# A change to a kernel

A Trainium2 kernel in raw Bass. Each change is traced through the code before it is run; then its result is given, and at the end why.

## The inputs

From the reference program:

~~~python
D_MODEL = 1024
BATCH = 1
SEQ = 1024
DEPTH = 1
D_MIX = D_MODEL
D_POOL = D_MIX // 2
POOL_WINDOWS = (2, 4, 8, 16)
N_POOL_GROUPS = len(POOL_WINDOWS)
POOL_GROUP = D_POOL // N_POOL_GROUPS
HEAD_DIM = 64
D_ATTN = D_MIX - D_POOL
N_HEADS = D_ATTN // HEAD_DIM
N_KV_HEADS = 2
GQA_GROUP = N_HEADS // N_KV_HEADS
D_KV = N_KV_HEADS * HEAD_DIM
WINDOW = 128
BLOCK = 128
IN_WIDTHS = (D_POOL, D_POOL, D_ATTN, D_KV, D_KV, D_ATTN)
D_IN = sum(IN_WIDTHS)
EPS = 1e-6
NEG_INF = -1e30
CHUNK = 64
Q_BLOCK = 128
H_FOX = 8
H_CHK = 8
W_FOX = H_FOX * HEAD_DIM
W_CHK = H_CHK * HEAD_DIM
LEFT_CHUNKS = 8
MAX_REL = 128
N_REL = 2 * MAX_REL + 1
N_BRANCH = 2
D_FF = 4 * D_MODEL
NEG = -1e30
N_IN = 3 * W_FOX + H_FOX + 3 * W_CHK + N_BRANCH * D_MODEL
SPLITS = tuple(np.cumsum([W_FOX, W_FOX, W_FOX, H_FOX, W_CHK, W_CHK, W_CHK]).tolist())
_drawn_inputs = setup_inputs
def setup_inputs(seed=0):
    out = dict(first_inputs(seed))
    for name, value in second_inputs(seed + 1).items():
        if name != "x":
            out[name + "_2"] = value
    return out
def setup_inputs(seed=0):
    import zlib
    import numpy as np
    out = dict(_drawn_inputs(seed))
    spreads = {}
    factors = {'attn_sinks': 5.432,
     'norm1_2': 8.0,
     'rel_bias_2': 3.264,
     'norm2_2': 3.597,
     'final_norm_2': 2.673}
    for name, (base, spread) in spreads.items():
        noise = np.random.default_rng([zlib.crc32(name.encode()), seed]).standard_normal(out[name].shape)
        drawn = base * np.exp(spread * noise) if base else spread * noise
        out[name] = __import__('jax').numpy.asarray(drawn.astype(out[name].dtype))
    for name, factor in factors.items():
        out[name] = (out[name] * factor).astype(out[name].dtype)
    return out
~~~

## The kernel

This version passes the check below. Parts that the changes do not touch are left out, as marked.

~~~python
import concourse.bass as bass
from concourse import mybir
from contextlib import ExitStack
F32 = mybir.dt.float32
F32R = mybir.dt.float32r
ALU = mybir.AluOpType
ACT = mybir.ActivationFunctionType
EPS = 1e-6
NEG = -1e30
BIG = 3.0e38
H = 512
ROUNDS = 4
# ... lines 13 to 22 stand in the diff
    def __init__(self, plan, engine, name, urgency, unit=1, slack=0):
        self.engine, self.name, self.urgency, self.unit = engine, name, urgency, unit
        self.slack = slack
        self.steps = []
        self.sem = plan.scope.enter_context(plan.nc.semaphore(name))
        plan.streams.append(self)
    def __call__(self, cost, emit, *after):
        flat, todo = [], list(after)
        while todo:
            a = todo.pop(0)
            if isinstance(a, (list, tuple)):
                todo = list(a) + todo
            elif a is not None:
                flat.append(a)
        s = Step(self, self.unit * (len(self.steps) + 1), cost, emit, flat)
        self.steps.append(s)
        return s
class Plan:
# ... lines 41 to 43 left out
    def merge(self):
        steps = [s for st in self.streams for s in st.steps]
        for s in steps:
            s.late = s.urgency
        best = None
        for n in range(ROUNDS):
            queues = self.forward(n > 0)
            end = max(s.done for s in steps if s.stream.unit == 1)
            if best is None or end < best[0]:
# ... lines 53 to 55 left out
    def backward(self, queues, end):
        users = {}
        last = {}
        for e, q in queues.items():
            for i, s in enumerate(q):
                users.setdefault(s, [])
                if i + 1 < len(q) and e == "tensor":
                    users[s].append((q[i + 1], 0))
                elif s.value < s.stream.unit * len(s.stream.steps):
                    users[s].append((s.stream.steps[s.value // s.stream.unit], 0))
                for d in s.after:
                    users.setdefault(d, []).append((s, delay(d.stream.engine, e) + s.stream.slack))
        for s in sorted(users, key=lambda s: -s.begin):
            done = min([u.late - gap for u, gap in users[s]], default=end)
            s.late = done - (s.cost + 2500 if s.stream.unit == 16 else s.cost)
    def forward(self, ranked):
        queues = {e: [] for e in ("tensor", "vector", "scalar", "gpsimd", "sync")}
        free = dict.fromkeys(queues, 0.0)
        by = {e: [s for s in self.streams if s.engine == e] for e in queues}
        at = {s.name: 0 for s in self.streams}
        wire = port = 0.0
        left = sum(len(s.steps) for s in self.streams)
        for s in self.streams:
            for st in s.steps:
                st.begin = st.done = None
        while left:
            best = None
            for e, streams in by.items():
                mine = None
                for s in streams:
                    i = at[s.name]
# ... lines 87 to 93 stand in the diff
                        t = max(t, d.done + delay(d.stream.engine, e) + s.slack)
                    if st.shared:
                        t = max(t, port - 130)
                    rank = st.late if ranked else st.urgency
                    if mine is None or (t, rank) < mine[:2]:
                        mine = (t, rank, s.name, st, s)
                if mine and (best is None or mine[0] < best[0]):
                    best = (mine[0], e, mine[3], mine[4])
            if best is None:
                stuck = [(s.name, at[s.name], [(d.stream.name, d.value) for d in s.steps[at[s.name]].after
                                               if d.done is None])
                         for s in self.streams if at[s.name] < len(s.steps)]
                raise ValueError("no step can begin: %r" % stuck[:12])
            t, e, st, s = best
            st.begin = t
            if st.shared:
                port = t + st.cost
            if s.unit == 16:
                wire = max(wire, t + 1600) + st.cost
                st.done = wire + 900
                free[e] = t + 430
            else:
                st.done = t + st.cost
                free[e] = st.done
            at[s.name] += 1
            queues[e].append(st)
            left -= 1
        return queues
    def emit(self, engine, queue):
        seen = {}
        for st in queue:
            for d in st.after:
                if seen.get(d.stream.name, 0) < d.value:
                    engine.wait_ge(d.stream.sem, d.value)
                    seen[d.stream.name] = d.value
            st.emit(engine).then_inc(st.stream.sem, st.stream.unit)
def delay(source, sink):
    return 260 if sink == "tensor" else 200 if source == "tensor" or source == sink else 140
class Ring:
    def __init__(self, n):
        self.n, self.next, self.users = n, 0, [[] for _ in range(n)]
    def take(self):
        i = self.next % self.n
        self.next += 1
        old, self.users[i] = self.users[i], []
        return i, old
    def free(self, i, *steps):
        self.users[i] = [s for s in steps if s is not None]
# ... lines 142 to 145 left out
def act(n):
    return 95 + 0.83 * n
def dve_shared(n):
    return Shared(75 + 1.04 * n)
# ... lines 150 to 155 left out
def two_block_kernel(nc, xt, w1, wo1, w2, wfa, wba, wbb, wo2, wup, wdn, poolw, vec, alibi, relb,
# ... lines 157 to 159 left out
    oad = nc.dram_tensor("oa_scratch", (4, 128, 1024), F32, kind="Internal").ap()
    obd = nc.dram_tensor("ob_scratch", (4, 128, 1024), F32, kind="Internal").ap()
    gd = nc.dram_tensor("gate_scratch", (16, 128, 1024), F32, kind="Internal").ap()
    cd = nc.dram_tensor("c_scratch", (64, 128), F32, kind="Internal").ap()
    x2d = nc.dram_tensor("x2_scratch", (2, 128, 8, H), F32, kind="Internal").ap()
    fd = nc.dram_tensor("f_scratch", (7, 128, 14, H), F32, kind="Internal").ap()
    fsd = nc.dram_tensor("fs_scratch", (2, 128, 4, H), F32, kind="Internal").ap()
    with ExitStack() as scope:
# ... lines 168 to 170 left out
        def region(*groups):
            size = 0
            for g in groups:
                with ExitStack() as st:
                    total = 0
                    for name, shape, dt in g:
# ... lines 177 to 180 left out
                        named[name] = sb(st, name, shape, dt)
                size = max(size, total)
            sb(scope, "hold_%d" % len(holds), [128, size // 4], F32)
            holds.append(size)
# ... lines 185 to 188 left out
        region([("Hh", [128, 2, 8, H], F32R)])
        region([("Hl", [128, 2, 8, H], F32R)])
        Hh, Hl = named["Hh"], named["Hl"]
        Wh = sb(scope, "Wh", [128, 2, 1024], F32R)
        Wl = sb(scope, "Wl", [128, 2, 1024], F32R)
        Wr = sb(scope, "Wr", [128, 3, 1024])
        region([("xa", [128, 2, 8, H], F32)],
# ... lines 196 to 226 left out
        T = named
        xa, C, y, xb, xe = T["xa"], T["C"], T["y"], T["xb"], T["xe"]
        acc, hb = T["acc"], T["hb"]
        def ps(name):
            return scope.enter_context(nc.psum_tensor(name, [128, H], F32))
# ... lines 232 to 251 left out
        a_w = Stream(P, "scalar", "act_weights", 5)
# ... lines 253 to 261 left out
        v_w = Stream(P, "vector", "dve_weights", 5)
# ... lines 263 to 265 left out
        d_w = [Stream(P, "sync", "dma_w%d" % i, 2, 16) for i in range(3)]
        d_x = [Stream(P, "sync", "dma_x%d" % i, 1, 16) for i in range(8)]
# ... lines 268 to 271 left out
        def dma(stream, dst, src, kb, *after):
            return stream(kb * 1024 / 360.0, lambda e: e.dma_start(dst, src), *after)
        def once(name, dst, src, kb, *after, urgency=1):
            return dma(Stream(P, "sync", name, urgency, 16), dst, src, kb, *after)
        raw_ring, w_ring = Ring(3), Ring(2)
        on_pool = [False]
        def split(src, dst_hi, dst_lo, waits, *loads_after, rows=1):
            r, old = raw_ring.take()
            dst = Wr[:, r, :] if rows == 1 else Wr[:, r, :].rearrange("p (n c) -> p n c", n=rows)
            ld = dma(d_w[r], dst, src, 512, old, *loads_after)
            hi = a_w(act(1024), lambda e: e.copy(dst_hi, Wr[:, r, :]), ld, waits)
            sub = g_w if on_pool[0] else v_w
            lo = sub(pool2(1024) if on_pool[0] else dve_shared(1024), lambda e: e.tensor_tensor(
                dst_lo, Wr[:, r, :], dst_hi.bitcast(F32), ALU.subtract), hi, waits)
            raw_ring.free(r, hi, lo)
            return hi, lo
        def weights(src, rows=1):
            w, old = w_ring.take()
            hi, lo = split(src, Wh[:, w, :], Wl[:, w, :], old, rows=rows)
            return w, hi, lo
        def mm_group(out_ap, terms, waits, cost):
            n = len(terms)
            last = None
            for i in range(0, n, 4):
                part = terms[i:i + 4]
                def emit(e, part=part, i=i):
                    for j, (st, mv, _) in enumerate(part):
                        m = e.matmul(out_ap, st, mv, start=(i + j == 0), stop=(i + j == n - 1))
                    return m
                need = [s for t in part for s in t[2]]
                last = pe(cost * len(part), emit, waits if i == 0 else None, need)
            return last
        def product(wslot, hi, lo, kcount, koff, mh, ml, ready, n=H):
            d, old = d_ring.take()
            wh = lambda k: Wh[:, wslot, (koff + k) * 128:(koff + k + 1) * 128]
            wl = lambda k: Wl[:, wslot, (koff + k) * 128:(koff + k + 1) * 128]
            ks = k_order if kcount == 8 else range(kcount)
            terms = [(wh(k), mh(k), ready(k)[0:1] + [hi]) for k in ks]
            terms += [(wh(k), ml(k), ready(k)) for k in ks]
            terms += [(wl(k), mh(k), [lo]) for k in ks]
            return d, mm_group(DB[d][:, 0:n], terms, old, 227 * n // H)
        k_order = list(range(8))
        h_ready = [[None] * 8 for _ in range(2)]
        h_users = [None, None]
        def proj(job, half):
            w, hi, lo = job
            d, t = product(w, hi, lo, 8, 0, lambda k: Hh[:, half, k, :], lambda k: Hl[:, half, k, :],
                           lambda k: h_ready[half][k])
# ... lines 320 to 322 left out
        def flush():
            while later:
                later.pop(0)[1]()
        def run_jobs(order, evac):
            for src, key, halves in order:
                job = weights(src)
                for half in halves:
                    d, t = proj(job, half)
                    w_ring.free(job[0], t)
                    for x in later:
                        x[0] -= 1
                    while later and later[0][0] <= 0:
                        later.pop(0)[1]()
                    f = evac(key, half, d, t)
                    if f:
                        later.append(list(f))
        def split_to(hi_ap, lo_ap, src, n, waits, after, pool_lo):
            hi = a_norm(act(n), lambda e: e.copy(hi_ap, src), after, waits)
            lo = (g_w if pool_lo else v_nlo)(pool2(n) if pool_lo else dve_shared(n), lambda e: e.tensor_tensor(
                lo_ap, src, hi_ap.bitcast(F32), ALU.subtract), hi, after)
            return hi, lo
        c_ld = once("dma_cst", cst[:, :], consts[:, 0:256], 128, urgency=0)
# ... lines 345 to 351 stand in the diff
        vt_free = [warm]
        s_ring.free(0, warm)
        mhalf = g_n(300, lambda e: e.memset(sm[:, 12:16], -0.5))
        ms_t = sb(scope, "ms_t", [128, 8])
        rs_t = sb(scope, "rs_t", [128, 8])
        acc_free = [[], []]
        hb_ring = Ring(3)
        every = slice(0, H)
        def squares(half, k, src, ready, cs=every, add=None):
            part, x, n = acc[:, half, cs], src[:, half, k, cs], cs.stop - cs.start
            if k == 0:
                s = a_sq(act(n), lambda e: e.activation(part, x, ACT.Square), ready, acc_free[half])
            else:
                i, old = hb_ring.take()
                s = a_sq(act(n), lambda e: e.activation(hb[:, i, cs], x, ACT.Square), ready, old)
                s = (add or v_sq)((pool2 if add else dve_shared)(n), lambda e: e.tensor_tensor(
                    part, part, hb[:, i, cs], ALU.add), s, acc_free[half])
                hb_ring.free(i, s)
            acc_free[half] = [s]
        def rstd(half, cs=every, bank=PV, old=None, extra=None):
            old = pv_ring.take()[1] if old is None else old
# ... lines 373 to 379 left out
            a = pe_norm((b1 - b0) * 112 + 350, sums, acc_free[half], old, c_ld)
# ... lines 381 to 391 left out
            return f
        def to_h(half, k, src, gcol, rs, waits):
            i, old = hb_ring.take()
            a = v_norm(dve(H) + 50, lambda e: e.scalar_tensor_tensor(
                hb[:, i, :], src[:, half, k, :], vc[:, gcol + k:gcol + k + 1], PV[:, :], ALU.mult, ALU.mult),
                rs, old, norm_in, loaded)
            hi = a_norm(act(H), lambda e: e.copy(Hh[:, half, k, :], hb[:, i, :]), a, waits)
            lo = v_nlo(dve_shared(H), lambda e: e.tensor_tensor(Hl[:, half, k, :], hb[:, i, :],
                                                          Hh[:, half, k, :].bitcast(F32), ALU.subtract), hi, waits)
            hb_ring.free(i, hi, lo)
            h_ready[half][k] = [hi, lo]
            return a, lo
        norm_in = []
        xl = [[None] * 4 for _ in range(2)]
        d_x[0].urgency = 0
        for i in range(3):
            d_w[i].urgency = 2 * i + 1
# ... lines 409 to 416 stand in the diff
        v_x = [Stream(P, "vector", "dve_x%d" % i, 4 * i) for i in range(2)]
        hb_ring = Ring(2)
        for half in range(2):
# ... lines 420 to 429 stand in the diff
            rs = rstd(half)
            rsb_ready[half] = a_norm(act(H), lambda e, half=half: e.copy(rsb[:, half, :], PV[:, :]), rs)
            pv_ring.free(0, rsb_ready[half])
        norm1_end = [lo] + rsb_ready
        v_sq.urgency = 0
        hb_ring = Ring(4)
        def scaled(half, d, t):
            return v_ev(dve(H), lambda e: e.tensor_tensor(DB[d][:, :], DB[d][:, :], rsb[:, half, :], ALU.mult), t,
                        rsb_ready[half])
        def cols(half):
            return slice(half * H, half * H + H)
        def q_evac(QQ, half, d, t, waits):
            cs, bank = cols(half), DB[d]
            h0 = a_ev(act(H), lambda e: e.activation(QQ(0)[0:64, cs], bank[0:64, :], ACT.Copy, scale=0.125), t, waits)
            h1 = a_ev(act(H), lambda e: e.activation(QQ(1)[64:128, cs], bank[64:128, :], ACT.Copy, scale=0.125), t)
            l0 = v_ev(dve(H), lambda e: e.scalar_tensor_tensor(
                QQ(0)[64:128, cs], bank[0:64, :], 0.125, QQ(0)[0:64, cs].bitcast(F32), ALU.mult, ALU.subtract), h1)
            l1 = v_ev(dve(H), lambda e: e.scalar_tensor_tensor(
                QQ(1)[0:64, cs], bank[64:128, :], 0.125, QQ(1)[64:128, cs].bitcast(F32), ALU.mult, ALU.subtract), h1)
            d_ring.free(d, l1)
            return [h1, l1]
        def k_evac(K, kset, half, d, t, waits):
            cs, bank = cols(half), DB[d]
            r = [slice(0, 64), slice(64, 128)]
            for h in range(2):
                hi = a_ev(act(H), lambda e, h=h: e.copy(K[r[h], h, 0, cs], bank[r[h], :]), t, waits)
            ends = [hi]
            for h in range(2):
                lo = v_ev(dve(H), lambda e, h=h: e.tensor_tensor(
                    K[r[h], h, 1, cs], bank[r[h], :], K[r[h], h, 0, cs].bitcast(F32), ALU.subtract), hi)
                ends.append(lo)
                ends.append(dma(d_k[kset][half][h], K[r[1 - h], h, :, cs].bitcast(F32), K[r[h], h, :, cs].bitcast(F32),
# ... lines 462 to 464 left out
        def v_copy(d, t, scale=None):
            if scale is not None:
                a = v_ev(dve(H), lambda e: e.tensor_tensor(vt[:, :], DB[d][:, :], rsb[:, scale, :], ALU.mult), t,
                         rsb_ready[scale], vt_free[0])
            else:
                a = a_ev(act(H), lambda e: e.copy(vt[:, :], DB[d][:, :]), t, vt_free[0])
            d_ring.free(d, a)
            return a
        def v_evac(V, half, ready, waits):
            d, old = d_ring.take()
# ... lines 475 to 482 left out
            hi = a_ev(act(H), lambda e: e.copy(dst[:, :, :, 0:64], src), t, waits)
            lo = v_ev(dve(H), lambda e: e.tensor_tensor(dst[:, :, :, 64:128], src,
                                                        dst[:, :, :, 0:64].bitcast(F32), ALU.subtract), hi, waits)
# ... lines 486 to 488 left out
        al = once("dma_alibi", alb[:, :, :], alibi, 1024, xl[1][3])
# ... lines 490 to 495 left out
        def swa_front(qt, b):
# ... lines 497 to 499 left out
            si, sold = s_ring.take()
            pi, pold = spr.take()
# ... lines 502 to 504 left out
            def qk(e):
                for hh in range(2):
                    o = S[si][:, hh * 256 + lo_col:hh * 256 + 256]
                    q = QQs[:, qt % 3, hh, b * 128:b * 128 + 128]
                    ks = slice(b * 128 + 128 - n, b * 128 + 128)
                    e.matmul(o, q, Ks[:, g, 0, ks], start=True, stop=False)
                    m = e.matmul(o, q, Ks[:, g, 1, ks], start=False, stop=True)
# ... lines 512 to 521 left out
            for hh in range(2):
                ex = a_exp(act_exp(n), lambda e, hh=hh: e.activation(
                    SPv[:, hh, lo_col:256], SPv[:, hh, lo_col:256], ACT.Exp, bias=nm[:, hh:hh + 1], scale=-1.0,
# ... lines 525 to 528 left out
            nr = [v_nrm(dve2(n), lambda e: e.tensor_scalar(
                      SPv[:, 0, lo_col:256], SPv[:, 0, lo_col:256], ri[:, 0:1], None, ALU.mult), rc),
                  a_nrm(act(n) + 60, lambda e: e.activation(
                      SPv[:, 1, lo_col:256], SPv[:, 1, lo_col:256], ACT.Copy, scale=ri[:, 1:2]), rc)]
            return (qt, b, pi, nr)
        def swa_back(row):
# ... lines 535 to 537 left out
            ti, told = t_ring.take()
            xi, xold = ptr.take()
# ... lines 540 to 550 left out
            hi = a_pt(act(n), lambda e: e.copy(ph[:, lo_col:H], TB[ti][:, lo_col:H]), t, xold, norm1_end)
            lo = v_pt(dve(n), lambda e: e.tensor_tensor(pl[:, lo_col:H], TB[ti][:, lo_col:H],
                                                        ph[:, lo_col:H].bitcast(F32), ALU.subtract), hi, xold)
            t_ring.free(ti, lo)
            _, pvold = pv_ring.take()
            def pv(e):
                todo = [(kb, p) for kb in kbs for p in (ph, pl)]
                for i, (kb, p) in enumerate(todo):
# ... lines 559 to 563 left out
            for hh in range(2):
                ct = C[hh * 64:hh * 64 + 64, half, 4 + qt, (b % 4) * 128:(b % 4) * 128 + 128]
                c = a_o(act(128), lambda e, hh=hh, ct=ct: e.copy(ct, PV[64:128, hh * 128:hh * 128 + 128]), p, norm1_end)
# ... lines 567 to 578 left out
        def silu2(d, t):
            i, old = tg_ring.take()
            a = a_ev(act(H), lambda e: e.activation(tg[:, i, :], DB[d][:, :], ACT.Tanh, scale=0.5), t, old)
# ... lines 582 to 589 left out
        def ev1(key, half, d, t):
            kind, i = key
# ... lines 592 to 603 left out
            elif kind == "ag":
                s, st = silu2(d, t)
                ct = C[:, half, 4 + i, :]
                f = v_ev(dve_shared(H), lambda e: e.scalar_tensor_tensor(ct, ct, 0.5, tg[:, s, :], ALU.mult, ALU.mult),
                         st, o_done[i, half])
                tg_ring.free(s, f)
                c_done[half, 4 + i] = f
            elif kind == "u":
# ... lines 612 to 618 left out
                cp = v_ev(dve(H), lambda e: e.tensor_tensor(into, DB[d][:, :], rsb[:, half, :], ALU.mult), t,
# ... lines 620 to 624 left out
                for lv in range(g + 1):
                    dst, sh = bufs[lv % 2], 1 << lv
                    off2 = off + sh
                    last = v_ev(dve_shared(528 - off2), lambda e, dst=dst, src=src, off2=off2, off=off, sh=sh:
# ... lines 629 to 632 left out
                if half == 0:
                    m = v_ev(90, lambda e: e.tensor_tensor(pt[:, 0:16], src[:, 16:32], rcp[:, g, :], ALU.mult), waits, rc_ld)
                    v_ev(90, lambda e: e.tensor_tensor(pt[:, 0:16], pt[:, 0:16], uu[:, 16:32], ALU.subtract), m)
                    f = v_ev(dve_shared(496), lambda e: e.scalar_tensor_tensor(
                        pt[:, 16:H], src[:, 32:528], 1.0 / w, uu[:, 32:528], ALU.mult, ALU.subtract), last)
                else:
                    f = v_ev(dve_shared(H), lambda e: e.scalar_tensor_tensor(
                        pt, src[:, 16:528], 1.0 / w, uu[:, 16:528], ALU.mult, ALU.subtract), waits)
# ... lines 641 to 645 left out
        def pool_mix(g, half, s, st):
                m, old = d_ring.take()
                mx = pe(858, lambda e: e.matmul(DB[m][:, :], pwt[:, g * 128:g * 128 + 128], pb[:, half, :],
                                                start=True, stop=True), pooled[g, half], old, pw)
                pb_free[half] = mx
                f = v_ev(dve(H), lambda e: e.scalar_tensor_tensor(
                    C[:, half, g, :], DB[m][:, :], sm[:, 8 + g:9 + g], tg[:, s, :], ALU.mult, ALU.mult),
                    mx, st, hsc, norm1_end)
                d_ring.free(m, f)
                tg_ring.free(s, f)
                c_done[half, g] = f
        pooled, gated = {}, {}
        attn1_end = []
        J = lambda lst: [(w1[n], key, halves) for n, key, halves in lst]
        both = [0, 1]
        first = ((12, ("k", 0)), (8, ("q", 0)), (13, ("v", 0)), (9, ("q", 1)))
        places = ((QQs[:, 2, 0, :], QQs[:, 2, 1, :]), (T["W4"][:, 0, :], T["W4"][:, 1, :]),
# ... lines 663 to 687 stand in the diff
        on_pool[0] = True
        d_ring.n = 5
        d_ring.users += [list(s_ring.users[i]) for i in range(2)]
        together(0, resident[0], resident[1])
        together(0, resident[2])
# ... lines 693 to 698 stand in the diff
        w_ring.free(0, together(1, resident[2]))
        w_ring.free(1, together(1, resident[3]))
        flush()
        for i in range(2):
            s_ring.users[i] = d_ring.users[3 + i]
        d_ring.n = 3
        d_ring.next = 0
        attention1(0)
        attention1(1)
        run_jobs(J([(10, ("q", 2), both)]), ev1)
        attention1(2)
        run_jobs(J([(11, ("q", 3), both)]), ev1)
        attention1(3)
        run_jobs(J([(14 + i, ("ag", i), both) for i in range(3)]), ev1)
        attn1_end[:] = st1["end", 3] + st1["end", 2]
        pw = once("dma_poolw", pwt[:, :], poolw, 256, attn1_end)
        rc_ld = once("dma_counts", rcp[:, :, :], consts[:, 256:320], 32, attn1_end)
# ... lines 716 to 723 left out
        for half in range(2):
            for c in range(4):
                xb_ld[half, c] = dma(d_x[half * 4 + c], xb[:, half, 2 * c:2 * c + 2, :],
                                     xt[half, :, 2 * c:2 * c + 2, :], 512, attn1_end, xb_ld.get((half, c - 1)))
        k_order[:] = [4, 5, 6, 0, 1, 2, 3, 7]
        for half in range(2):
            old = h_users[half]
            for i, k in enumerate(k_order):
                h_ready[half][k] = list(split_to(Hh[:, half, k, :], Hl[:, half, k, :], C[:, half, k, :], H,
                                                 old, c_done[half, k], i % 3 == 1))
        y_ready = {}
        def ev2(n, half, d, t):
            cp = a_ev(act(H), lambda e: e.copy(y[:, half, n, :], DB[d][:, :]), t, h_ready[half][n], h_ready[half][7], h_ready[half][k_order[4]])
            d_ring.free(d, cp)
            y_ready[half, n] = cp
            squares(half, n, y, [cp] + attn1_end)
        def residual_and_norm(half):
            rs = rstd(half)
            xs = []
            for k in range(8):
# ... lines 744 to 746 left out
                b = v_res(dve_shared(H), lambda e, yk=yk, xk=xk: e.tensor_tensor(xk, xk, yk, ALU.add), a, xb_ld[half, k // 2])
                xs.append(b)
            pv_ring.free(0, a)
            sp = dma(d_s[half], x1d[half], xb[:, half, :, :], 2048, xs[-1])
            for k in range(8):
                squares(half, k, xb, xs[k])
# ... lines 753 to 756 left out
            return sp, [b, a, lo, h_ready[half][7][0]], xs[-1]
        for half in range(2):
            on_pool[0] = False
            run_jobs([(wo1[n], n, [half]) for n in range(8)], ev2)
            if half == 0:
                x1_spill0, _, y0_end = residual_and_norm(0)
# ... lines 763 to 765 left out
        nb, osb, fat, SP, PTb = T["nb"], T["os"], T["fat"], T["SP"], T["PTb"]
        fT = tg[0:16, :, :].rearrange("p a b -> p (a b)")
        cq, LL, triu = T["cq"], T["LL"], T["triu"]
        tri_ld = once("dma_triu", triu[:, :], consts[:, 320:448], 64, norm2_end)
        f_parts = {}
        def forget_weights():
            r, rold = raw_ring.take()
            w, wold = w_ring.take()
            ld = dma(d_w[r], Wr[:, r, 0:64], wfa, 32, rold)
            src = Wr[:, r, 0:64].rearrange("p (k c) -> p k c", k=8)
            dst = Wh[:, w, 0:128].rearrange("p (k c) -> p k c", k=8)
            hi = a_w(act(64), lambda e: e.copy(dst[:, :, 0:8], src), ld, wold)
            lo = v_w(dve(64), lambda e: e.tensor_tensor(dst[:, :, 8:16], src, dst[:, :, 0:8].bitcast(F32),
                                                        ALU.subtract), hi)
            raw_ring.free(r, hi, lo)
            return w, dst, lo
        def forget_proj(job, half):
            w, Wf, ready = job
            d, old = d_ring.take()
            terms = [(Wf[:, k, :], Hh[:, half, k, :], h_ready[half][k][0:1] + [ready]) for k in range(8)]
            terms += [(Wf[:, k, :], Hl[:, half, k, :], h_ready[half][k]) for k in range(8)]
# ... lines 787 to 789 left out
            c = a_ev(act(H), lambda e: e.copy(fT[:, half * H:half * H + H], DB[d][0:16, :]), t)
            d_ring.free(d, c)
            f_parts[half] = c
        def forget_cumulate():
            _, old = pv_ring.take()
# ... lines 795 to 803 left out
            cp = a_sq(act(128), lambda e: e.copy(ft, PV[:, 0:128].rearrange("p (b c) -> p b c", b=8)), t, norm2_end)
# ... lines 805 to 808 left out
            v = v_res(80, lambda e: e.scalar_tensor_tensor(a_, z, 0.0, m_, ALU.max, ALU.subtract), v)
            a = a_sq(300, lambda e: e.activation(a_, a_, ACT.Exp, scale=-1.0), v)
            v = v_res(80, lambda e: e.tensor_scalar(a_, a_, 1.0, None, ALU.add), a)
            a = a_sq(1600, lambda e: e.activation(a_, a_, ACT.Ln), v)
            v = v_res(80, lambda e: e.tensor_tensor(LL[:, :, :], m_.rearrange("p b h -> p h b"),
                                                   a_.rearrange("p b h -> p h b"), ALU.subtract), a)
# ... lines 815 to 819 left out
            a = a_sq(act(64), lambda e: e.copy(LL[:, :, :], PV[:, 64:128].rearrange("p (h b) -> p h b", h=8)), t)
# ... lines 821 to 826 left out
            a = a_sq(act(128), lambda e: e.activation(triu[0:64, :], PV[0:64, 128:256], ACT.Copy, scale=-1.0), t)
            pv_ring.free(0, a)
            s = dma(d_s[2], cd, triu[0:64, :], 32, a)
            return c1, s
        slot = []
        for par in range(2):
            slot.append({"QQ": T["QQ%d" % par], "K": T["K%d" % par], "V": T["V%d" % par]})
# ... lines 834 to 839 left out
        def head_bias(hd):
            s = hd % 2
            if hd < 8:
                ld = dma(d_nb[s], nb[:, s, :],
                         bass.AP(cd.tensor, hd * 1024, [[0, 128], [1, 1024]]), 512, nb_free[s], cstate["spill"])
                return [ld]
            h = hd - 8
            ld = dma(d_nb[s], nb[:, s, 384:640], relb[h], 128, nb_free[s])
            a = g_b(pool(384), lambda e: e.tensor_copy(nb[:, s, 0:384], vc[:, RELC + h:RELC + h + 1].broadcast_to([128, 384])),
                    nb_free[s], g_b.steps[-1])
            b = g_b(150, lambda e: e.memset(nb[64:128, s, 0:64], NEG), a)
            c = g_b(150, lambda e: e.memset(nb[0:64, s, 576:640], NEG), ld, b)
            return [ld, a, b, c]
        def row_front(hd, qb, bias):
# ... lines 854 to 858 left out
            pi, pold = spr2.take()
# ... lines 860 to 883 left out
            for ci_, (a0, a1) in enumerate(chunks):
                si, sold = s_ring.take()
# ... lines 886 to 900 left out
            ex = a_exp(act_exp(nk), lambda e: e.activation(buf, buf, ACT.Exp, bias=nm, scale=-1.0, accum_out=ls), mx)
# ... lines 902 to 904 left out
        def pair_back(hd, j, rows):
# ... lines 906 to 909 left out
            for kb in range(rows[0]["k0"], q1 + 1):
                qs = [q for q, r in ((0, rows[0]), (1, rows[1])) if r["k0"] <= kb <= 2 * j + q]
                blocks.append((kb, qs))
# ... lines 913 to 915 left out
            for b in full + part:
                if used + len(b[1]) > 4:
                    groups.append(cur)
                    cur, used = [], 0
                cur.append(b)
                used += len(b[1])
            groups.append(cur)
            _, pvold = pv_ring.take()
            n_mm = 2 * len(blocks)
            done = 0
            for gi, grp in enumerate(groups):
                ti, told = t_ring.take()
                xi, xold = ptr2.take()
                lay, off = [], 0
                for kb, qs in grp:
                    lay.append((kb, qs, off))
                    off += 128 * len(qs)
                def tr(e, lay=lay, ti=ti):
                    for kb, qs, o in lay:
                        for i, q in enumerate(qs):
# ... lines 936 to 942 left out
                hi = a_pt(act(off), lambda e, ph=ph, ti=ti, off=off: e.copy(ph, TB[ti][:, 0:off]), t, xold, x_end)
                lo = v_pt(dve(off), lambda e, ph=ph, pl=pl, ti=ti, off=off: e.tensor_tensor(
                    pl, TB[ti][:, 0:off], ph.bitcast(F32), ALU.subtract), hi, xold)
                t_ring.free(ti, lo)
                def pv(e, lay=lay, ph=ph, pl=pl, done=done):
                    i = done
# ... lines 949 to 956 left out
                done += 2 * len(grp)
# ... lines 958 to 960 left out
            oi, oold = os_ring.take()
            c = a_o(act(256), lambda e: e.copy(osb[0:64, oi, :], PV[64:128, 0:256]), pp, oold, x_end)
# ... lines 963 to 966 left out
            w = dma(d_o[oi], dst[h // 2, hh * 64:hh * 64 + 64, j * 256:j * 256 + 256], osb[0:64, oi, :], 64, o)
# ... lines 968 to 976 left out
        def ev3(key, half, d, t):
            kind, pr = key
# ... lines 979 to 1011 left out
        def gates(ids, waits=None):
            def ev(i, half, d, t):
                if waits is None:
                    s, old = tg_ring.take()
# ... lines 1016 to 1018 left out
                a = a_ev(act(H), lambda e: e.activation(dst, DB[d][:, :], ACT.Tanh, scale=0.5), t, old)
                d_ring.free(d, a)
                if waits is None:
                    w = dma(d_g[s], gd[i, :, cols(half)], dst, 256, a)
# ... lines 1023 to 1042 left out
        def load_o(which, src, waits):
            for i in range(4):
                o_ready[which, i] = split(src[i], oh[:, i, :], ol[:, i, :], waits, list(o_spill[which, i].values()))
        def branch(job, n2, half, which):
            w, hi, lo = job
            cs = cols(half)
            return product(w, hi, lo, 4, n2 * 4, lambda k: oh[:, k, cs], lambda k: ol[:, k, cs],
                           lambda k: list(o_ready[which, k]))
# ... lines 1051 to 1055 left out
        def raw_buf(r):
            return Wr[:, r, :] if r < 3 else gap
        def raw_job(src, n):
            r, old = raw4.take()
            return r, dma(d_w4[r], raw_buf(r)[:, 0:n], src, n // 2, old)
        def wslot(buf, i, kn):
            return buf[:, i // 2, (i % 2) * H:(i % 2) * H + kn * 128].rearrange("p (j f) -> p j f", j=kn)
        def operand(src, kn, *ready):
            i, old = wq.take()
            wh, wl = wslot(Wh, i, kn), wslot(Wl, i, kn)
            hi = a_w(act(128 * kn), lambda e: e.copy(wh, src), ready, old)
            lo = v_w(dve_shared(128 * kn), lambda e: e.tensor_tensor(wl, src, wh.bitcast(F32), ALU.subtract), hi, old)
            return i, hi, lo
        def block_of(slot, k):
            return slot[k] if isinstance(slot, list) else slot[:, k, :]
# ... lines 1071 to 1074 left out
        def weight_sums(jobs, cut, kn, which):
            (r0, l0), (r1, l1) = jobs
# ... lines 1077 to 1080 left out
            cost = pool2(128 * kn)
            if 5 in which:
                s1 = g_s(cost, lambda e: e.tensor_tensor(sx[0], A21, A22, ALU.add), l1, sx_users[0])
                s2 = g_s(cost, lambda e: e.tensor_tensor(sx[1], sx[0], A11, ALU.subtract), s1, l0, sx_users[1])
                source[6], source[5] = (sx[1], s2), (sx[0], s1)
                used1.append(s1)
            if 7 in which:
                s3 = g_s(cost, lambda e: e.tensor_tensor(sx[2], A11, A21, ALU.subtract), l0, l1, sx_users[2])
                source.update({1: (A11, l0), 2: (A12, l0), 4: (A22, l1), 7: (sx[2], s3)})
                used0.append(s3)
                used1.append(s3)
            if 5 in which:
                s4 = g_s(cost, lambda e: e.tensor_tensor(sx[3], A12, sx[1], ALU.subtract), s2, l0, sx_users[3])
# ... lines 1094 to 1097 left out
        def group(classes, evac, spare=None):
# ... lines 1099 to 1102 left out
            for jobs, cut, kn, which, act_slots in classes:
                found, used = weight_sums(jobs, cut, kn, which)
# ... lines 1105 to 1109 left out
            for p, bk in early_order if spare else all_order if len(source) == 7 else one_class_order:
# ... lines 1111 to 1118 left out
                first = bk not in begun
                begun.add(bk)
                wh, wl = wslot(Wh, w, kn), wslot(Wl, w, kn)
                terms = [(wh[:, k, :], block_of(sh, k), slot_ready[name][k][0:1] + [hi]) for k in range(kn)]
                terms += [(wh[:, k, :], block_of(sl, k), slot_ready[name][k]) for k in range(kn)]
                terms += [(wl[:, k, :], block_of(sh, k), [lo]) for k in range(kn)]
                t = None
                for i in range(0, len(terms), 4):
                    part = terms[i:i + 4]
                    def emit(e, part=part, i=i, n=len(terms), bank=bank, first=first):
                        for j, (st, mv, _) in enumerate(part):
                            m = e.matmul(bank[:, :], st, mv, start=first and i + j == 0, stop=i + j == n - 1,
                                         skip_group_check=not first)
                        return m
                    t = pe(227 * len(part), emit, (t_ring.users[1] if bk == 3 else gate[bk]) if i == 0 else None,
# ... lines 1134 to 1141 left out
            for i, p in enumerate((5, 6, 7, 3)):
# ... lines 1143 to 1147 left out
        def to_whole_jobs():
            for i in range(2):
                w_ring.users[i] = wq.users[2 * i] + wq.users[2 * i + 1]
            for i in range(3):
                raw_ring.users[i] = raw4.users[i]
            w_ring.next, raw_ring.next = wq.next // 2 % 2, raw4.next % raw4.n % 3
        def to_half_jobs():
            for i in range(4):
                wq.users[i] = list(w_ring.users[i // 2])
            for i in range(3):
                raw4.users[i] = raw_ring.users[i]
            wq.next, raw4.next = w_ring.next % 2 * 2, raw_ring.next % 3
        ma_done = {}
        att_end = pass6 + pass7
        def load_gate(i, *waits):
            ld = dma(d_gl[i % 4], gate_place(i)(i % 8, slice(0, 1024)), gd[i], 512, gate_end[i, 0], gate_end[i, 1],
                     waits, gate_end.get(i - 4))
            gate_end[i] = gate_end[i, 0] = gate_end[i, 1] = ld
# ... lines 1166 to 1171 left out
        place = {"T1": (0, 0), "T3": (1, 0), "T2": (1, 1), "T4": (0, 1)}
# ... lines 1173 to 1175 left out
        for k in range(4):
            ld = dma(d_o4[k], o_raw[:, k, :], oad[k], 512, att_end, list(o_spill[0, k].values()))
            hi = a_t(act(1024), lambda e, k=k: e.copy(oh[:, k, :], o_raw[:, k, :]), ld, pass6)
            lo = v_t(dve_shared(1024), lambda e, k=k: e.tensor_tensor(
                ol[:, k, :], o_raw[:, k, :], oh[:, k, :].bitcast(F32), ALU.subtract), hi, pass6)
            o_split.append([hi, lo])
        for name, k0 in (("B11", 0), ("B21", 2), ("B22", 2)):
            slot_ready[name] = o_split[k0:k0 + 2]
        for name, (half, j) in place.items():
# ... lines 1185 to 1187 left out
        def less(e, out, a, b):
            return e.tensor_tensor(out, a, b, ALU.subtract)
        for k in range(2):
            x = {(t, j): o_raw[:, k + 2 * j, cols(t)] for t in both for j in both}
            made = {}
            made["T1"] = v_t(dve_shared(H), lambda e, x=x: less(e, x[0, 0], x[1, 0], x[0, 0]), o_split[k])
            made["T3"] = v_t(dve_shared(H), lambda e, x=x: less(e, x[1, 0], x[1, 1], x[1, 0]), made["T1"], o_split[k + 2])
            made["T2"] = v_t(dve_shared(H), lambda e, x=x: less(e, x[1, 1], x[1, 1], x[0, 0]), made["T1"], made["T3"])
# ... lines 1196 to 1211 left out
        def branch_evac(n0):
# ... lines 1213 to 1222 left out
            def evac(p, bank, t):
# ... lines 1224 to 1239 left out
                i, dst, key = (2, u3, "u3") if p == 5 else (1, u2, "u2")
# ... lines 1241 to 1296 left out
        for half in both:
# ... lines 1298 to 1301 left out
        for half in range(2):
# ... lines 1303 to 1333 left out
        for half in range(2):
# ... lines 1335 to 1354 left out
        for name, half, k0 in (("B11", 0, 0), ("B21", 0, 4), ("B12", 1, 0), ("B22", 1, 4)):
# ... lines 1356 to 1505 left out
        def reload(half, c, after):
            ld = dma(d_x[half * 4 + c], xe[:, half, 2 * c:2 * c + 2, :], x2d[half, :, 2 * c:2 * c + 2, :], 512,
# ... lines 1508 to 1512 left out
        for st in d_w4:
# ... lines 1514 to 1571 left out
        def next_chunk(which, at):
            c, kn, p0 = chunks[at]
            sent = [s for g in range(p0, p0 + kn) for s in f_spill[g]]
            for i, p in enumerate(classes[which]):
                late = std_done[min(5 + i, 7)] if at == 0 and which == 1 else None
# ... lines 1577 to 1580 left out
        for step in range(18):
# ... lines 1582 to 1592 left out
            parts = []
            for n in sorted(set(at.values()), reverse=True):
                c, kn, _ = chunks[n]
                jobs = [raw_job(wdn[c, 2 * j + i, :, 1024 - 256 * kn:1024], 256 * kn) for i in range(2)]
# ... lines 1597 to 1601 left out
        for half in range(2):
# ... lines 1603 to 1618 left out
        def last_finals(cuts, one, other):
            def scale(k, cs, bank, *after):
# ... lines 1621 to 1637 left out
            done = [g_q(pool2(n), lambda e, xk=xe[:, 1, k, cs]: e.tensor_tensor(xk, xk, spread, ALU.mult), cp, x_add[1, k])
# ... lines 1639 to 1658 left out
        v_fin.urgency = 4
        pv_ring.free(0, final(0))
        v_fin.urgency = 1
# ... lines 1662 to 1664 left out
        places = [(Wh[:, i, :], Wl[:, i, :]) for i in (w_ring.next % 2, 1 - w_ring.next % 2)]
# ... lines 1666 to 1672 left out
        for cs in quarters:
            for n in range(8):
                d, old = d_ring.take()
                hi, lo = last_jobs[n // 2]
                wh, wl = (x[:, n % 2 * H:n % 2 * H + H].rearrange("p (k f) -> p k f", k=4) for x in places[n // 2])
# ... lines 1678 to 1694 left out
        with nc.Block() as block:
            @block.tensor
            def _(e):
                P.emit(e, queues["tensor"])
            @block.vector
            def _(e):
                P.emit(e, queues["vector"])
            @block.scalar
            def _(e):
                P.emit(e, queues["scalar"])
            @block.gpsimd
            def _(e):
                P.emit(e, queues["gpsimd"])
            @block.sync
            def _(e):
                P.emit(e, queues["sync"])
                for s in written:
                    e.wait_ge(s.stream.sem, s.value)
# ... lines 1713 to 1724 left out
def layouts(i):
    import numpy as np
    def jobs(w, k=8):
# ... lines 1728 to 1746 left out
    a = dict(
        xt=i["x"][0].T.reshape(8, 128, 2, H).transpose(2, 1, 0, 3),
        w1=jobs(i["w_in"][0]),
# ... lines 1750 to 1767 left out
~~~

## The check

Each version is built for the chip and then run in the instruction-level simulator with its race detector on. The run must end, and the outputs must be finite and agree with the reference within bounds. A version can fail by a data race, a semaphore race, a deadlock, NaN or inf, wrong values, a read of memory that it has not written, or a refusal by the build. The simulator fills memory that was never written with NaN and refuses most reads of bytes that still belong to an earlier tile. The race detector takes semaphore waits and drains, with what follows from them, as order. Queue order serves between TensorE's matmuls and transposes, except in the row-tile case below; on another engine it does not order a compute instruction's write after an earlier compute instruction's read, whatever the distance. It also counts as data races, when nothing orders them, two engines on one PSUM bank and 32-partition quadrant, reads included; two matmuls from different row tiles of one tiling mode into one bank and quadrant; and two Pool instructions in which different Q7 cores both read or both write the same 16 partitions, the cores being counted from each operand's start partition. A wait on an engine's compute instruction covers its earlier compute instructions. Most reads of SBUF or PSUM bytes last written under another tensor's name are refused, padding included.

## Change 1, to the kernel above

~~~diff
--- before.py
+++ after.py
@@ -13,10 +13,10 @@
 class Shared(float):
     pass
 class Step:
-    __slots__ = ("shared", "stream", "value", "cost", "emit", "after", "begin", "done", "urgency", "late")
+    __slots__ = ("behind", "shared", "stream", "value", "cost", "emit", "after", "begin", "done", "urgency", "late")
     def __init__(self, stream, value, cost, emit, after):
         self.stream, self.value, self.cost, self.emit, self.after = stream, value, cost, emit, after
-        self.begin = self.done = None
+        self.begin = self.done = self.behind = None
         self.shared = isinstance(cost, Shared)
         self.urgency = stream.urgency
 class Stream:
@@ -87,7 +87,7 @@
                     if i >= len(s.steps):
                         continue
                     st = s.steps[i]
-                    if any(d.done is None for d in st.after):
+                    if any(d.done is None for d in st.after) or st.behind and st.behind.begin is None:
                         continue
                     t = free[e]
                     for d in st.after:
@@ -345,7 +345,7 @@
         loaded = once("dma_vec", vc[:, :], vec, 34, urgency=-1)
         nsink = v_norm(dve(8), lambda e: e.tensor_scalar(sm[:, 0:8], vc[:, SINK:SINK + 8], -1.0, None, ALU.mult), loaded)
         hsc = v_norm(dve(4), lambda e: e.tensor_scalar(sm[:, 8:12], vc[:, PSC:PSC + 4], 0.5, None, ALU.mult), loaded)
-        n_warm = 20
+        n_warm = 12
         z = g_n(500, lambda e: e.memset(vt[:, :], 0.0))
         for i in range(n_warm):
             warm = pe_warm(430 if i < 12 else 215, lambda e: e.matmul(S[0][:, 0:128], vt[:, 0:128], vt[:, 0:128], start=True, stop=True), z)
@@ -409,8 +409,11 @@
         for half in range(2):
             for c in range(4):
                 d_x[half * 4 + c].urgency = 4 * half + (2 if c else 0)
-                xl[half][c] = dma(d_x[half * 4 + c], xa[:, half, 2 * c:2 * c + 2, :],
-                                  xt[half, :, 2 * c:2 * c + 2, :], 512)
+                if half + c:
+                    ld = dma(d_x[half * 4 + c], xa[:, half, 2 * c:2 * c + 2, :], xt[half, :, 2 * c:2 * c + 2, :], 512)
+                    xl[half][c] = [ld, ld]
+                else:
+                    xl[0][0] = [once("dma_first%d" % k, xa[:, 0, k, :], xt[0, :, k, :], 256, urgency=k) for k in range(2)]
                 d_x[half * 4 + c].urgency = 1
         rsb, rsb_ready = T["rsb"], [None, None]
         a_x = [Stream(P, "scalar", "act_x%d" % i, 4 * i) for i in range(2)]
@@ -420,10 +423,10 @@
             v_sq.urgency = 4 * half
             for c in range(4):
                 for k in (2 * c, 2 * c + 1):
-                    squares(half, k, xa, xl[half][c])
+                    squares(half, k, xa, xl[half][c][k % 2])
                     g = vc[:, G_PRE + k:G_PRE + k + 1]
                     hi = a_x[half](act(H) + 130, lambda e, k=k, g=g, half=half: e.activation(
-                        Hh[:, half, k, :], xa[:, half, k, :], ACT.Copy, scale=g), xl[half][c], loaded)
+                        Hh[:, half, k, :], xa[:, half, k, :], ACT.Copy, scale=g), xl[half][c][k % 2], loaded)
                     lo = v_x[half](dve_shared(H), lambda e, k=k, g=g, half=half: e.scalar_tensor_tensor(
                         Hl[:, half, k, :], xa[:, half, k, :], g, Hh[:, half, k, :].bitcast(F32), ALU.mult, ALU.subtract), hi)
                     h_ready[half][k] = [hi, lo]
@@ -663,25 +666,46 @@
                   (Wh[:, 0, :], Wl[:, 0, :]), (Wh[:, 1, :], Wl[:, 1, :]))
         def together(half, *jobs):
             banks_ = [d_ring.take() for _ in jobs]
-            for k in range(0, 8, 2):
+            for ks in ((0,), (1,), (2, 3), (4, 5), (6, 7)):
                 for (wh, wl, hi, lo, key), (d, old) in zip(jobs, banks_):
                     for n, (W, X, wr) in enumerate(((wh, Hh, hi), (wh, Hl, hi), (wl, Hh, lo))):
-                        def emit(e, k=k, n=n, W=W, X=X, d=d):
-                            for j in (k, k + 1):
+                        def emit(e, ks=ks, n=n, W=W, X=X, d=d):
+                            for j in ks:
                                 m = e.matmul(DB[d][:, :], W[:, j * 128:j * 128 + 128], X[:, half, j, :],
                                              start=(j + n == 0), stop=(j == 7 and n == 2))
                             return m
-                        t = pe(454, emit, [h_ready[half][j][n == 1] for j in (k, k + 1)], wr, old)
+                        t = pe(227 * len(ks), emit, [h_ready[half][j][n == 1] for j in ks], wr[ks[0] > 1], old)
             h_users[half] = t
             for (wh, wl, hi, lo, key), (d, old) in zip(jobs, banks_):
                 f = ev1(key, half, d, t)
                 if f:
                     later.append(list(f))
             return t
+        slices = []
+        def sliced(jobs, parts):
+            took = [raw_ring.take() for _ in jobs]
+            his, los = [[] for _ in jobs], [[] for _ in jobs]
+            for a, b in parts:
+                for i, (src, wh, wl) in enumerate(jobs):
+                    r, old = took[i]
+                    raw = Wr[:, r, a:b]
+                    if a == 0:
+                        ld = once("dma_slice%d" % i, raw, src[:, a:b], (b - a) / 2, old)
+                        slices.append(ld)
+                    else:
+                        ld = dma(d_w[r], raw, src[:, a:b], (b - a) / 2, old)
+                    his[i].append(a_w(act(b - a), lambda e, a=a, b=b, raw=raw, wh=wh: e.copy(wh[:, a:b], raw), ld))
+                    los[i].append(v_w(dve_shared(b - a), lambda e, a=a, b=b, raw=raw, wh=wh, wl=wl: e.tensor_tensor(
+                        wl[:, a:b], raw, wh[:, a:b].bitcast(F32), ALU.subtract), his[i][-1]))
+            for i, (r, old) in enumerate(took):
+                raw_ring.free(r, his[i][-1], los[i][-1])
+            return list(zip(his, los))
         a_w.urgency = v_w.urgency = 1
         resident = []
+        opened = sliced([(w1[n], *place) for (n, key), place in zip(first[:2], places)], ((0, 256), (256, 1024)))
         for (n, key), (wh, wl) in zip(first, places):
-            resident.append((wh, wl, *split(w1[n], wh, wl, None), key))
+            hi, lo = opened.pop(0) if opened else ([step, step] for step in split(w1[n], wh, wl, None))
+            resident.append((wh, wl, hi, lo, key))
         a_w.urgency = v_w.urgency = 5
         for i in range(3):
             d_w[i].urgency = 2
@@ -693,6 +717,10 @@
         together(0, resident[3])
         flush()
         together(1, resident[0])
+        opening = [xl[0][0][0], loaded, slices[0], xl[0][0][1], slices[1], xl[0][1][0],
+                   d_w[0].steps[0], d_w[1].steps[0], xl[0][2][0], xl[0][3][0], c_ld, d_w[2].steps[0]]
+        for first_one, second in zip(opening, opening[1:]):
+            second.behind = first_one
         st1["freed"] = together(1, resident[1])
         for i in range(4):
             spr.users[i] = [st1["freed"]]
~~~

### Trace

1. Hunks in order, no judgement.
 - `Step` gains a slot `behind`, set to None.
 - `forward` also skips a head step whose `behind` has not begun.
 - `n_warm` goes from 20 to 12; it touches PSUM `S[0]` and reads `vt`.
 - The x load for half 0, c 0 becomes two DMAs, `dma_first0` and `dma_first1`, into `xa[:, 0, k, :]`. Other `xl` entries become `[ld, ld]`.
 - `squares` and the `Hh` copy index `xl[half][c][k % 2]`.
 - `together` iterates over (0,), (1,), (2,3), (4,5), (6,7) and waits on `wr[ks[0] > 1]`.
 - New `sliced` loads jobs 0 and 1 in columns 0:256 and 256:1024 of `Wr`, with semaphores `dma_slice0/1` and `d_w[0/1]`.
 - `resident` now holds lists for hi and lo.
 - `opening` links twelve sync DMAs through `behind`.

2. Can `behind` stop the merge? A skipped head leaves `best` None only if nothing else can begin. The chain is first0, `loaded`, slice0, first1, slice1, `xl[0][1]`, `d_w[0].steps[0]`, `d_w[1].steps[0]`, `xl[0][2]`, `xl[0][3]`, `c_ld`, `d_w[2].steps[0]`. The slices and `d_w` loads carry only `old` from fresh slots 0, 1, 2, which are empty unless unseen lines took one. The x loads, `loaded` and `c_ld` have no `after`. Each is the first step of its own stream, so no stream order runs against the chain. First trip: first0 begins, then `loaded`; last: `c_ld`, then `d_w[2].steps[0]`. `forward` clears every `begin` before each round, so a later round does not see stale values. The chain is acyclic and its first member is free.

3. Does the emitted order need more than this? `behind` adds no semaphore wait; it only places one DMA after another on sync. No data claim rests on it. Each consumer still names in `after` its own DMA or a step ordered behind it. Since each queue comes from a simulated order in which every dependency is done first, the queues cannot wait in a ring.

4. Warm-up: `z` zeroes `vt`, twelve matmuls write `S[0][:, 0:128]`, each with start and stop. `warm` is bound to the twelfth, and `vt_free` and `s_ring.free(0, warm)` use it. The condition `i < 12` is simply always true. Nothing reads the eight matmuls that were removed.

5. x loads. For half 0, c 0: `if half + c` is 0, so `xl[0][0]` holds two steps. k = 0 writes `xa[:, 0, 0, :]` from `xt[0, :, 0, :]`, both [128, 512], 256 KB; k = 1 likewise. Readers: k = 0 uses index 0, k = 1 index 1. For k = 5 (c 2), `xl[0][2][1]` is the whole pair's load. Last, half 1, k = 7, is `xl[1][3][1]`, covering rows 6:8. `alb` waits on `xl[1][3]`, a list, which `__call__` flattens. Every read has the DMA that filled it.

6. `d_x[0]` now has no x-input step. Does a later value go wrong? `Stream.__call__` computes `unit * (len(steps) + 1)`, so the first `xb` load on it gets 16 instead of 32, and waiters take `d.value`. That load waits for `attn1_end`, far after `Hh` was derived from `xa`. It closes by construction of the value.

7. `sliced`, by hand. `took`: slots 0 and 1. Part (0, 256), i = 0: `dma_slice0` writes `Wr[:, 0, 0:256]`, 128 KB, value 16; `a_w` copies to `wh[:, 0:256]` waiting on it; `v_w` subtracts into `wl[:, 0:256]` waiting on the copy. i = 1 does the same on slot 1. Part (256, 1024): `d_w[0]` writes columns 256:1024, value 16, then copy and subtract. Could the subtract read `Wr` before its DMA? It waits for the copy, which itself waited for the DMA, so the order follows. The lambdas bind `a`, `b`, `raw`, `wh`, `wl` as defaults, and `dma` captures its own arguments, so no late binding.

8. Two DMAs of one slot in flight: is a semaphore shared? Slice 0 counts on `dma_slice0`, the second on `d_w[0]`. The Trainium skill's DMA page warns that two in-flight DMAs on one semaphore can meet a wait early; here each has its own. The next user of `d_w[0]` is `first[3]` through `split`, value 32, waiting for `his[0][-1]` and `los[0][-1]`. Its value-16 waiter is that very `his[0][-1]`, so increment and wait are ordered.

9. Slot reuse: that fourth job overwrites all of `Wr[:, 0, :]`, while only the last hi and lo are named. The earlier hi and lo are earlier steps of the same streams, `a_w` and `v_w`, on the same engines; a wait on an engine's compute instruction covers its earlier compute instructions. Job 2 takes slot 2, as `raw_ring.next` is 2 after `took`.

10. The `resident` unpacking: `opened.pop(0)` gives `(his, los)`, two lists of two. For jobs 2 and 3 the generator over `split(...)` yields `[hi, hi]` and `[lo, lo]`. Its outer iterable is evaluated immediately, with the current `n`, `wh`, `wl`. All four tuples have five fields, as `together` expects.

11. `together` waits. `ks = (0,)`: `0 > 1` is False, so `wr[0]`, and the matmul reads columns 0:128. `ks = (1,)`: `1 > 1` is False, `wr[0]`, columns 128:256, still inside slice 0. `ks = (2,3)`: `wr[1]`, columns 256:512, inside slice 1. Last, (6,7): columns 768:1024, `wr[1]`. For n = 2 the operand is `wl` and `wr` is `lo`, so the residual slice is waited for too. `h_ready[half][j][n == 1]` picks `Hl` only for n = 1.

12. Accumulation flags: start holds at j = 0, n = 0 only. j = 1, n = 0 gives 1 and j = 0, n = 1 gives 1, so neither restarts the bank. Stop is at j = 7, n = 2. The 24 matmuls per bank are unchanged in number. Two jobs interleave in separate `DB` banks, so one start does not clear the other's bits; the PSUM page puts that clearing at one bank by written quadrants.

13. Release of the borrowed weight places: `st1["freed"]` is the last PE step of `together(1, resident[1])`, after `together(1, resident[0])` in the same `pe` stream; PE waited on both hi and lo slices of each, so later writers of those places are ordered behind the copies as well.

14. Legality and space: ScalarE copies SBUF to SBUF, VectorE subtracts SBUF inputs starting at partition 0, DMAs keep dtype F32. No tensor is added. Four semaphores are added; the total cannot be formed from the printed lines.

15. Weighing: the riskiest access is the PE read of `W[:, 128:256]` under `wr[0]`; the slice bound 256 closes it. Slot 0's reuse is closed by the last hi and lo. Residual doubt lies in unprinted uses of `xl` and the semaphore total. The forecast is a pass.

Verdict before the run: it passes the check (chance of passing: 90 in 100).

### Result

The version passed the check. It also gave the right result on a Trainium2 chip.

## Why change 1 passed

A near version failed with a semaphore race:

~~~text
SemaphoreRace: Activation (I-16198) waits for semaphore $127 dma_w0 >= 16, which can be met by SP (I-20531) (incremented it to 16) and also by SP (I-20535) (incremented it to 32): on hardware the wait may pass after either.
~~~

From that version to this one:

~~~diff
--- before.py
+++ after.py
@@ -682,4 +682,5 @@
                     later.append(list(f))
             return t
+        slices = []
         def sliced(jobs, parts):
             took = [raw_ring.take() for _ in jobs]
@@ -689,5 +690,9 @@
                     r, old = took[i]
                     raw = Wr[:, r, a:b]
-                    ld = dma(d_w[r], raw, src[:, a:b], (b - a) / 2, old)
+                    if a == 0:
+                        ld = once("dma_slice%d" % i, raw, src[:, a:b], (b - a) / 2, old)
+                        slices.append(ld)
+                    else:
+                        ld = dma(d_w[r], raw, src[:, a:b], (b - a) / 2, old)
                     his[i].append(a_w(act(b - a), lambda e, a=a, b=b, raw=raw, wh=wh: e.copy(wh[:, a:b], raw), ld))
                     los[i].append(v_w(dve_shared(b - a), lambda e, a=a, b=b, raw=raw, wh=wh, wl=wl: e.tensor_tensor(
@@ -713,6 +718,6 @@
         flush()
         together(1, resident[0])
-        opening = [xl[0][0][0], loaded, d_w[0].steps[0], xl[0][0][1], d_w[1].steps[0], xl[0][1][0],
-                   d_w[0].steps[1], d_w[1].steps[1], xl[0][2][0], xl[0][3][0], c_ld, d_w[2].steps[0]]
+        opening = [xl[0][0][0], loaded, slices[0], xl[0][0][1], slices[1], xl[0][1][0],
+                   d_w[0].steps[0], d_w[1].steps[0], xl[0][2][0], xl[0][3][0], c_ld, d_w[2].steps[0]]
         for first_one, second in zip(opening, opening[1:]):
             second.behind = first_one
~~~

The change could most easily have broken where one raw slot is filled by two DMAs, neither of which waits for the other. In `sliced`, both parts of job 0 carry only `old`, so both loads into `Wr[:, 0, :]` can be in flight together. The line `ld = once("dma_slice%d" % i, raw, src[:, a:b], (b - a) / 2, old)` gives the part with `a == 0` its own semaphore. The other part stays on `d_w[r]`, whose first value is then 16, and its copy waits for that value.

The near version put both parts on `d_w[r]`. Its message says that Activation waits for `dma_w0 >= 16`, and that both the increment to 16 and the one to 32 can meet it. The waiter is likely the `a_w` copy of columns 0:256, and the two increments likely the two slice loads of slot 0. The DMA page of the Trainium skill gives the rule: engines finish independently, so the early completions of a second DMA can fill the first one's count.

The second use of `dma_w0`, the fourth job's load, waits for `his[0][-1]` and `los[0][-1]`. The first of these already waited for 16, so that increment is ordered after the wait. In `together`, `wr[ks[0] > 1]` keeps blocks 0 and 1 inside the 256 columns of the first slice.

The trace in hindsight. The forecast was right. Step 8 decided it: it names the separate semaphores and the early-wait hazard, and orders the later increment to 32 behind the value-16 waiter. The claim of step 2, "Each is the first step of its own stream", holds for all twelve, `d_w[2].steps[0]` being job 2's load.

Steps 2 and 14 leaned on left-out lines, for empty ring slots and for the semaphore total. The result settles both doubts: the merge finished, and the build found room for the four new semaphores.

To carry over. When one load is cut into several DMAs that may be in flight together, check that each has its own semaphore, or that a later increment is ordered behind every wait for the earlier value or behind the increments that such a wait counts.
